# Four-layer modulated trunk of convolution, RWKV scan and attention layers

A Trainium2 kernel in Tile, and a series of changes to it. Each change is traced through the code, then its result is given.

The kernel runs a residual trunk over 768 tokens; every change lies in `rwkv_scan`, which handles eight pairs of heads (`NT` = 8) in two directions and 12 chunks of 64 tokens. `scan` is the serial recurrence of a pair in 72 steps, while `side(p)` spreads `load_inverse`, `inverse`, `values` and the first half of `inverse64` of the next pair, the second half of its own pair's `inverse64` and `centre` of the previous pair over 72 slots, each with an `early` and a `late` list. `tc.manual_schedule` keeps the tensor, vector, scalar and gpsimd engines in code order, and the framework adds the semaphores and hands out tile slots. In PSUM the tag `aux` has one slot, which `px`, `pv`, `gm` and `gv` share in turn. A tile's slot is free again only when every instruction that touches the tile has run.

## The inputs

The reference program's inputs, by name, type and shape:

~~~text
x: float32 [1, 512, 1024]
c: float32 [1, 1024]
ctx: float32 [1, 256, 1024]
c_ctx: float32 [1024]
norm_g: float32 [4, 1024]
mod_w: float32 [4, 1024, 3072]
mod_b: float32 [4, 3072]
conv_w_in: float32 [2, 1024, 3072]
conv_dw: float32 [2, 31, 1024]
conv_db: float32 [2, 1024]
conv_ln_g: float32 [2, 1024]
conv_ln_b: float32 [2, 1024]
conv_w_out: float32 [2, 1024, 1024]
rwkv_mu: float32 [1, 6, 1024]
rwkv_w_r: float32 [1, 1024, 1024]
rwkv_w_k: float32 [1, 1024, 1024]
rwkv_w_v: float32 [1, 1024, 1024]
rwkv_w_g: float32 [1, 1024, 1024]
rwkv_w0: float32 [1, 2, 1024]
rwkv_w1: float32 [1, 2, 1024, 64]
rwkv_w2: float32 [1, 2, 64, 1024]
rwkv_a0: float32 [1, 2, 1024]
rwkv_a1: float32 [1, 2, 1024, 64]
rwkv_a2: float32 [1, 2, 64, 1024]
rwkv_k_k: float32 [1, 1024]
rwkv_k_a: float32 [1, 1024]
rwkv_r_k: float32 [1, 16, 64]
rwkv_ln_g: float32 [1, 1024]
rwkv_ln_b: float32 [1, 1024]
rwkv_w_o: float32 [1, 1024, 1024]
attn_w_in: float32 [1, 1024, 6144]
attn_q_g: float32 [1, 128]
attn_k_g: float32 [1, 128]
attn_w_out: float32 [1, 2048, 1024]
final_g: float32 [1024]
~~~

## The kernel

This version passes the check below. Parts that the changes do not touch are left out, as marked.

~~~python
from contextlib import ExitStack
import numpy as np
import concourse.bass as bass
import concourse.tile as tile
from concourse import mybir
F32 = mybir.dt.float32
F32R = mybir.dt.float32r
AF = mybir.ActivationFunctionType
ALU = mybir.AluOpType
AX = mybir.AxisListType
PSUM = bass.MemoryType.PSUM
DRAM = bass.MemoryType.DRAM
D = 1024
P = 128
NT = D // P
CTX = 256
SEQ = 512
TOK = CTX + SEQ
CW = 31
PAD = CW // 2
DEPTH = 4
C_ID, C_ONE, C_BLK, C_TRI, C_MASK, C_END = 0, 128, 256, 384, 512, 640
def shape_constants():
# ... lines 24 to 30 left out
    c[:, C_MASK:C_MASK + P] = np.tile(m, (2, 1))
# ... lines 32 to 41 left out
class Trunk:
    def __init__(self, tc, I, out, upto=DEPTH, dumps=None):
        self.tc, self.nc, self.I, self.out = tc, tc.nc, I, out
        self.upto, self.dumps = upto, dumps or {}
    marks = None
    def mark(self, label):
        if self.marks is not None:
            self.marks.append((int(self.nc.get_next_instruction_name()[2:]), label))
    def vec(self, name, n=1):
        b = self.vbase[name]
        return self.VT[:, b:b + NT * n]
    def load_vectors(self, ctx):
        nc, tc, I = self.nc, self.tc, self.I
        rows = []
        def add(name, ap, n):
            rows.append((name, ap, n * NT))
# ... lines 58 to 74 left out
        self.VT = self.cp.tile([P, nt * P], F32, name="VT")
        self.vbase = {}
        with tc.tile_pool(name="vr", bufs=1) as vp, tc.tile_pool(name="vps", bufs=2, space=PSUM) as vps:
            VR = vp.tile([P, nt, P], F32, name="VR")
# ... lines 79 to 89 left out
            for t in range(nt):
                ps = vps.tile([P, P], F32, name="vps")
                nc.tensor.transpose(ps, VR[:, t, :], self.ident)
                nc.vector.tensor_copy(self.VT[:, t * P:(t + 1) * P], ps)
    def wload(self, src, kt, cols, lo_eng):
        nc = self.nc
        n = kt * cols
        raw = self.wp.tile([P, 1024], F32, tag="wraw", name="wraw")
        nc.sync.dma_start(raw[:, :n].rearrange("p (k c) -> p k c", c=cols),
                          src.rearrange("(k p) c -> p k c", p=P))
        hi = self.wp.tile([P, 1024], F32R, tag="whi", name="whi")
        nc.scalar.activation(hi[:, :n], raw[:, :n], AF.Copy)
        lo = self.wp.tile([P, 1024], F32R, tag="wlo", name="wlo")
# ... lines 103 to 105 left out
    def mm3(self, segs, w, x, kt, m0=0, m=P, k0=0, first=True, last=True):
        nc = self.nc
        (wh, wl), (xh, xl) = w, x
        for k in range(kt):
            for i, (a, b) in enumerate(((wh, xh), (wh, xl), (wl, xh))):
                for ps, ts in segs:
                    nc.tensor.matmul(ps, a[:, k, m0:m0 + m], b[k0 + k][:, ts],
                                     start=first and k == 0 and i == 0,
                                     stop=last and k == kt - 1 and i == 2)
    def modulation(self, i):
# ... lines 116 to 118 left out
        for n in range(6):
            ps = self.ps_s.tile([P, 512], F32, tag="sm", name="mps")
            for h in range(2):
                raw = self.mp.tile([P, 4, 512], F32, tag="mraw", name="mraw")
# ... lines 123 to 128 left out
            row = self.mp.tile([2, 512], F32, tag="mrow", name="mrow")
            nc.vector.tensor_copy(row, ps[0:2, :])
            pt = self.ps_s.tile([P, 512], F32, tag="sm", name="mpt")
# ... lines 132 to 142 left out
    def shift_c(self, i, m, s):
        return self.modT[i][:, m, s:s + 1]
    def gate_c(self, i, m, s):
        return self.modT[i][:, 16 + m, s:s + 1]
    def stat_begin(self, lat_only=False):
        self.stat_ps = self.ps_b.tile([P, 1024], F32, tag="big", name="stat")
        self.stat_segs = [(0, CTX, SEQ)] if lat_only else [(0, CTX, SEQ), (512, 0, CTX)]
    def stat_add(self, m):
        nc = self.nc
        sq = self.tp.tile([P, TOK], F32, tag="sq", name="sq")
        for o, t0, n in self.stat_segs:
            nc.scalar.activation(sq[:, t0:t0 + n], self.xs(m, o // 512), AF.Square)
            nc.tensor.matmul(self.stat_ps[:, o:o + n], self.mean_m, sq[:, t0:t0 + n],
                             start=(m == 0), stop=(m == NT - 1))
    def stat_end(self):
        nc = self.nc
        self.rpool = ExitStack()
        rp = self.rpool.enter_context(self.tc.tile_pool(name="rp", bufs=1, side="right"))
        self.R = R = rp.tile([P, TOK], F32, tag="R", name="R", bufs=1)
        for o, t0, n in self.stat_segs:
            nc.scalar.activation(R[:, t0:t0 + n], self.stat_ps[:, o:o + n], AF.Sqrt, bias=self.eps_n)
            nc.vector.reciprocal(R[:, t0:t0 + n], R[:, t0:t0 + n])
    def segs_of(self, lat_only):
        return [(0, CTX, SEQ)] if lat_only else [(0, CTX, SEQ), (1, 0, CTX)]
    def normed(self, i, R, lat_only):
        nc = self.nc
        out = []
        for m in range(NT):
            hh, hl = self.hhi[:, m, :], self.hlo[:, m, :]
            t = self.tp.tile([P, TOK], F32, tag="t", name="t")
# ... lines 173 to 179 left out
    def conv_layer(self, i, j, lat_only, filler):
# ... lines 181 to 195 left out
        with tc.tile_pool(name="cv", bufs=1) as cv, tc.tile_pool(name="cd", bufs=1, space=DRAM) as cd:
            SGD = [cd.tile([P, TOK], F32, name=f"SGD{m}", tag=f"SGD{m}") for m in range(NT)]
            Y = [cv.tile([P, nout], F32, name=f"Y{m}", tag=f"Y{m}") for m in range(NT)]
            hx = self.hx
            for m in range(NT):
                pss = []
                for part in (1, 0, 2):
                    w = self.wload(w_in[:, part * D + m * P: part * D + (m + 1) * P], NT, P, nc.gpsimd)
                    ps = self.ps_b.tile([P, 1024], F32, tag="big", name="cps")
# ... lines 205 to 208 left out
                th = cv.tile([P, 1024], F32, tag="th", name="th")
                nn = 512 + (0 if lat_only else CTX)
                nc.scalar.activation(th[:, :nn], pb[:, :nn], AF.Tanh, scale=0.5)
                yp = cv.tile([P, width], F32, tag="yp", name="yp", bufs=2)
# ... lines 213 to 219 left out
                sg = cv.tile([P, TOK], F32, tag="sg", name="sg", bufs=2)
# ... lines 221 to 227 left out
                a2 = cv.tile([P, nout], F32, tag="a2", name="a2")
                for q in range(npool):
# ... lines 230 to 233 left out
                    else:
                        a3 = cv.tile([P, nout], F32, tag="a3", name="a3")
# ... lines 236 to 245 left out
            pm = self.ps_b.tile([P, 1024], F32, tag="big", name="pm")
            pq = self.ps_b.tile([P, 1024], F32, tag="big", name="pq")
            for m in range(NT):
                sq = self.tp.tile([P, 783], F32, tag="sq", name="sqy")
# ... lines 250 to 258 left out
            mean = cv.tile([P, TOK], F32, tag="a2", name="mean")
            rs = cv.tile([P, TOK], F32, tag="a3", name="rs")
            m2 = self.tp.tile([P, TOK], F32, tag="t", name="m2")
# ... lines 262 to 266 left out
            for m in range(NT):
                z = self.tp.tile([P, TOK], F32, tag="t", name="z")
                sg = cv.tile([P, TOK], F32, tag="sg", name="sg2", bufs=2)
# ... lines 270 to 281 left out
    def out_proj(self, i, w_out, y, segs):
# ... lines 283 to 285 left out
        for m in range(NT):
            w = self.wload(w_out[:, m * P:(m + 1) * P], NT, P, nc.gpsimd)
            ps = self.ps_b.tile([P, 1024], F32, tag="big", name="ops")
# ... lines 289 to 297 left out
    def rwkv_layer(self, i, dr):
        nc, tc, I = self.nc, self.tc, self.I
        keep = lambda n: [dr.tile([P, TOK], F32, name=f"{n}{m}", tag=f"{n}{m}") for m in range(NT)]
        self.dv, self.dbv, self.dg, self.dy = (keep(n) for n in ("dv", "dbv", "dg", "dy"))
        self.dF = [dr.tile([P, 6, TOK], F32, name=f"dF{m}", tag=f"dF{m}") for m in range(NT)]
        self.dvar = dr.tile([2 * NT, TOK], F32, name="dvar", tag="dvar")
# ... lines 304 to 307 left out
        with tc.tile_pool(name="rk", bufs=1) as rk:
            self.T = [rk.tile([P, TOK], F32, name=f"T{d}", tag=f"T{d}") for d in range(2)]
# ... lines 310 to 314 left out
            self.MS = rk.tile([P, 4, NT], F32, name="MS")
# ... lines 316 to 321 left out
            self.KB = rk.tile([P, 2, NT], F32, name="KB")
            nc.vector.tensor_scalar(out=self.KB[:, 0, :], in0=ka, scalar1=-1.0, scalar2=2.0, op0=ALU.mult, op1=ALU.add)
            nc.vector.tensor_scalar(out=self.KB[:, 1, :], in0=ka, scalar1=0.5, scalar2=None, op0=ALU.mult)
            self.a0h = rk.tile([P, 2 * NT], F32, name="a0h")
# ... lines 326 to 336 left out
        with ExitStack() as c3:
            self.open_pools(c3)
            hp = c3.enter_context(tc.tile_pool(name="yp", bufs=1))
            yh = hp.tile([P, NT, TOK], F32R, name="yh")
            yl = hp.tile([P, NT, TOK], F32R, name="yl")
            rs = hp.tile([2 * NT, TOK], F32, name="rs")
# ... lines 343 to 346 left out
            sel = hp.tile([2 * NT, NT, P], F32, name="sel")
            nc.vector.tensor_copy(sel.rearrange("r m (a c) -> r (m a) c", c=64),
                                  self.ident[0:2 * NT, 0:2 * NT].unsqueeze(2).to_broadcast([2 * NT, 2 * NT, 64]))
            for m in range(NT):
                y = self.tp.tile([P, TOK], F32, tag="t", name="yt")
                nc.sync.dma_start(y, self.dy[m])
                g = self.tp.tile([P, 2, TOK], F32, tag="yg", name="yg")
                nc.sync.dma_start(g[:, 0, :], self.dbv[m])
                nc.sync.dma_start(g[:, 1, :], self.dg[m])
                pr = self.ps_b.tile([P, 1024], F32, tag="big", name="pr")
# ... lines 357 to 366 left out
    def rwkv_features(self, i, c1):
        nc, tc, I = self.nc, self.tc, self.I
        hp = c1.enter_context(tc.tile_pool(name="h1", bufs=1))
        self.mark("L1norm")
        W, MB = TOK + 3, 10
        H = [hp.tile([P, W], F32, name=f"H{m}", tag=f"H{m}") for m in range(NT)]
        XX = [hp.tile([P, W - 2], F32, name=f"XX{m}", tag=f"XX{m}") for m in range(NT)]
        segs = [(0, CTX + 1, CTX, SEQ), (1, 0, 0, CTX)]
        for m in range(NT):
# ... lines 376 to 382 left out
            t = self.tp.tile([P, 783], F32, tag="sq", name="nb")
# ... lines 384 to 389 left out
        fp = c1.enter_context(tc.tile_pool(name="f1", bufs=1))
        mu = self.vec("mu", 6)
        class Mix:
            def __init__(mx, n):
                mx.n, mx.h, mx.l = n, [], []
            def step(mx):
# ... lines 396 to 398 left out
                t = self.tp.tile([P, 783], F32, tag="mt", name="mt")
# ... lines 400 to 402 left out
                h = fp.tile([P, W - 2], F32R, tag="mh", name="mh", bufs=MB)
                nc.scalar.activation(h, t, AF.Copy)
                l = fp.tile([P, W - 2], F32R, tag="ml", name="ml", bufs=MB)
# ... lines 406 to 408 left out
            def all(mx):
                for _ in range(NT):
                    mx.step()
                return mx.h, mx.l
        self.mark("L1lora")
        def project(w, x):
            ps = self.ps_b.tile([P, 1024], F32, tag="big", name="pps")
            self.mm3([(ps[:, 0:CTX], slice(0, CTX)), (ps[:, 512:1024], slice(CTX + 1, CTX + 1 + SEQ))], w, x, NT)
            return ps
        psegs = [(0, 0, CTX), (512, CTX, SEQ)]
        def evac(dst, ps, f):
            for o, t0, n in psegs:
                f(dst[:, t0:t0 + n], ps[:, o:o + n], t0, n)
        def lora(x, name):
            wr = self.wp.tile([P, 1024], F32, tag="wraw", name="lraw")
            wv = wr.rearrange("p (k c) -> p k c", c=P)
            for d in range(2):
                nc.sync.dma_start(wv[:, :, 64 * d:64 * d + 64], I[name][0][d].rearrange("(k p) c -> p k c", p=P))
            hi = self.wp.tile([P, 1024], F32R, tag="whi", name="lhi")
            nc.scalar.activation(hi, wr, AF.Copy)
            lo = self.wp.tile([P, 1024], F32R, tag="wlo", name="llo")
            nc.vector.tensor_tensor(out=lo, in0=wr, in1=hi.bitcast(F32), op=ALU.subtract)
            return (hi.rearrange("p (k c) -> p k c", c=P), lo.rearrange("p (k c) -> p k c", c=P)), x
        def wcol(name, m):
            return self.wload(I[name][0][:, m * P:(m + 1) * P], NT, P, nc.vector)
# ... lines 434 to 447 left out
        HA, HB = slice(0, 64), slice(64, 128)
        m1, m4, mk, mv, mr, mg = (Mix(n) for n in (1, 4, 2, 3, 0, 5))
        A2 = fp.tile([P, D], F32, name="A2")
        nc.sync.dma_start(A2, I["rwkv_a2"][0].rearrange("d l c -> (d l) c"))
        AL = fp.tile([P, TOK], F32, name="AL")
# ... lines 453 to 465 left out
        def k_body(m, ps):
            k = self.tp.tile([P, TOK], F32, tag="t", name="k")
            evac(k, ps, lambda d, p, t0, n: nc.scalar.activation(d, p, AF.Copy))
            for n, h in ((1, HA), (0, HB)):
                nc.sync.dma_start(self.dF[m][h, n, :], k[h])
            kp = fp.tile([P, TOK], F32, tag="f0", name="kp", bufs=2)
            nc.gpsimd.tensor_scalar(out=kp, in0=k, scalar1=self.vec("k_k")[:, m:m + 1], scalar2=0.0, op0=ALU.mult, op1=ALU.add)
            sq = self.tp.tile([P, TOK], F32, tag="sq", name="ksq")
            nc.scalar.activation(sq, kp, AF.Square)
            return kp, sq
        def k_post(m, st):
            kp, sq = st
            pn = self.ps_b.tile([P, 1024], F32, tag="big", name="pn")
            rn = fp.tile([P, TOK], F32, tag="f1", name="rn")
# ... lines 480 to 488 left out
        def v_body(m, ps):
            v = self.tp.tile([P, TOK], F32, tag="t", name="v")
            evac(v, ps, lambda d, p, t0, n: nc.scalar.activation(d, p, AF.Copy))
            nc.sync.dma_start(self.dv[m], v)
            if m == 0:
                last()
        def none(m, st):
            pass
        phase("L1v", "rwkv_w_v", mv, mr, v_body, none, ahead)
        ahead = [wcol("rwkv_w_r", 0), wcol("rwkv_w_r", 1)]
        def r_body(m, ps):
            r = self.tp.tile([P, TOK], F32, tag="t", name="r")
# ... lines 501 to 503 left out
            for d in range(2):
                pa = self.ps_b.tile([P, 1024], F32, tag="big", name="pa")
                w = slice(64 * d, 64 * d + 64)
                t = fp.tile([P, TOK], F32, tag=f"f{d}", name=f"ta{d}", bufs=2 - d)
# ... lines 508 to 513 left out
            k = self.tp.tile([P, TOK], F32, tag="mt2", name="kl")
            for n, h in ((1, HA), (0, HB)):
                nc.sync.dma_start(k[h], self.dF[m][h, n, :])
            q = self.tp.tile([P, TOK], F32, tag="sq", name="q")
            nc.vector.scalar_tensor_tensor(out=q, in0=k, scalar=self.vec("r_k")[:, m:m + 1], in1=r, op0=ALU.mult, op1=ALU.mult)
            u = fp.tile([P, TOK], F32, tag="f2", name="u")
# ... lines 520 to 524 left out
        def r_post(m, q):
            pb = self.ps_b.tile([P, 1024], F32, tag="big", name="pb")
            v = self.tp.tile([P, TOK], F32, tag="mt2", name="vl")
            nc.sync.dma_start(v, self.dv[m])
            bv = fp.tile([P, TOK], F32, tag="f3", name="bv")
            for o, t0, n in psegs:
                nc.tensor.matmul(pb[:, o:o + n], self.blk, q[:, t0:t0 + n], start=True, stop=True)
                nc.vector.tensor_tensor(out=bv[:, t0:t0 + n], in0=pb[:, o:o + n], in1=v[:, t0:t0 + n], op=ALU.mult)
            nc.sync.dma_start(self.dbv[m], bv)
        last2 = phase("L1r", "rwkv_w_r", mr, mg, r_body, r_post, ahead)
        ahead = [wcol("rwkv_w_g", 0), wcol("rwkv_w_g", 1)]
        def g_body(m, ps):
            g = self.tp.tile([P, TOK], F32, tag="t", name="g")
            evac(g, ps, lambda d, p, t0, n: nc.scalar.activation(d, p, AF.Silu))
            nc.sync.dma_start(self.dg[m], g)
            if m == 0:
                last2()
        phase("L1g", "rwkv_w_g", mg, None, g_body, none, ahead)
    def rwkv_scan(self, c2):
        nc, tc = self.nc, self.tc
        C = 64
        HF = 384
        NQ = 6
        EH = -float(np.exp(-0.5))
        tr = c2.enter_context(tc.tile_pool(name="tr", bufs=1))
        sc = c2.enter_context(tc.tile_pool(name="scn", bufs=2))
        ds = c2.enter_context(tc.tile_pool(name="dsc", bufs=2, space=DRAM))
        ps = c2.enter_context(tc.tile_pool(name="pscan", bufs=1, space=PSUM))
        ident = self.ident
        A, B = slice(0, 64), slice(64, 128)
        self.mark("L1scan")
        RW = [sc.tile([P, P], F32, name=f"RW{d}{e}", tag=f"RW{d}{e}", bufs=1) for d in range(2) for e in range(2)]
# ... lines 557 to 560 left out
        ARP = sc.tile([P, NQ, 2 * P], F32, name="ARP", tag="ARP", bufs=1)
        nc.gpsimd.memset(ARP[A, :, P:], 0.0)
        nc.gpsimd.memset(ARP[B, :, 0:P], 0.0)
        V = [sc.tile([P, HF + 2 * C], F32, name=f"V{d}", tag=f"V{d}", bufs=1) for d in range(2)]
# ... lines 565 to 567 left out
        blk2 = sc.tile([P, 2], F32, name="blk2", tag="blk2", bufs=1)
        nc.vector.tensor_copy(blk2, self.blk64[:, ::C])
        def pieces(h, d):
            if d == 0:
                return [(0, h * HF, HF)]
            return [(0, CTX + HF, HF - CTX), (HF - CTX, 0, CTX)] if h == 0 else [(0, CTX, HF)]
        def sm(name, tag="sm", bufs=3):
            return ps.tile([P, 512], F32, tag=tag, name=name, bufs=bufs)
        def aux(name):
            return sm(name, "aux", 1)
        ch = lambda a: a.rearrange("p (q t) -> p q t", t=C)
        def feats(p, h, d, G):
            F = tr.tile([P, 5, HF], F32, tag="F", name="F")
# ... lines 581 to 596 left out
            sg = tr.tile([P, HF], F32, tag="sg", name="sg")
# ... lines 598 to 604 left out
            def slot(s):
                M = tr.tile([P, HF], F32, tag="M", name="M")
                nc.gpsimd.tensor_scalar(out=M, in0=F[:, 4, :], scalar1=self.MS[:, 2 * s + 1, p:p + 1],
                                        scalar2=self.MS[:, 2 * s, p:p + 1], op0=ALU.mult, op1=ALU.add)
                nc.gpsimd.tensor_tensor(out=F[:, s, :], in0=F[:, s, :], in1=M, op=ALU.mult)
            slot(0)
            yield
            Dt = tr.tile([P, NQ, C + 1], F32, tag="Dt", name="Dt")
            iD = tr.tile([P, HF], F32, tag="sg", name="iD")
# ... lines 614 to 618 left out
            G["A", h, d] = Ah = sc.tile([P, NQ, C], F32, tag="A", name="A", bufs=2)
            nc.gpsimd.tensor_tensor(out=Ah, in0=ch(fv[2]), in1=Dt[:, :, 0:C], op=ALU.mult)
            DC = sc.tile([P, NQ], F32, tag="DC", name="DC", bufs=11)
            nc.vector.tensor_copy(DC.unsqueeze(2), Dt[:, :, C:])
            yield
            R = sc.tile([P, NQ, C], F32, tag="R", name="R", bufs=11)
# ... lines 625 to 629 left out
            BK = tr.tile([P, NQ, 2, C], F32, tag="BK", name="BK")
# ... lines 631 to 634 left out
        def grams(p, h, d, G):
            BK = G["BK", h, d]
            GM = sc.tile([P, NQ, 2 * P], F32, tag="GM", name="GM", bufs=10)
            G["GM", h, d] = GM
            pg = {}
            def gram(u):
                if u % 2 == 0:
                    pg[u] = sm("pg").rearrange("p (e c) -> p e c", c=2 * P)
                nc.tensor.matmul(pg[u - u % 2][:, u % 2, :], BK[:, u].rearrange("p s t -> p (s t)"), ARP[:, u, :], start=True, stop=True)
            def mask(u):
                nc.vector.tensor_tensor(out=GM[:, u:u + 2, :].rearrange("p e (a c) -> p (e a) c", c=P),
                                        in0=pg[u].rearrange("p e (a c) -> p (e a) c", c=P),
                                        in1=self.mask.unsqueeze(1).to_broadcast([P, 4, P]), op=ALU.mult)
# ... lines 648 to 661 left out
            BKT = sc.tile([P, NQ, P], F32, tag="BKT", name="BKT", bufs=10)
            G["BKT", h, d] = BKT
            pt = {}
            def turn(u):
                pt[u] = sm("pt").rearrange("p (e c) -> p e c", c=P)
                for e in range(3):
                    nc.tensor.transpose(pt[u][:, e, :], BK[:, u + e].rearrange("p s t -> p (s t)"), ident)
            mask(4)
            u0 = (h * 2 + d) * NQ
            for hd, rows in ((0, A), (1, B)):
                r0, c0 = hd * C, hd * P
                nc.sync.dma_start(G["gw"][hd, u0:u0 + NQ].rearrange("u s t -> s u t"), GM[r0:r0 + 32, :, c0:c0 + C])
                nc.sync.dma_start(G["gn"][hd, u0:u0 + NQ].rearrange("u s t -> s u t"), GM[r0 + 32:r0 + C, :, c0 + 32:c0 + C])
                nc.sync.dma_start(GM[rows, :, c0:c0 + C], G["A", h, d][rows])
            turn(0)
            yield
            nc.scalar.activation(BKT[:, 0:3, :], pt[0][:, 0:3], AF.Copy)
            turn(3)
            yield
            nc.scalar.activation(BKT[:, 3:6, :], pt[3][:, 0:3], AF.Copy)
            yield
        def values(p, h, G):
            VT = sc.tile([P, 2, NQ, P], F32, tag="VT", name="VT", bufs=3)
            G["VT", h] = VT
            pend = None
            for d in range(2):
                if d == 0:
                    dst = V[d][:, C:C + HF]
                else:
                    Vr = tr.tile([P, HF], F32, tag="Vr", name="Vr")
                    dst = Vr
                for o, t0, w in pieces(h, d):
                    nc.sync.dma_start(dst[:, o:o + w], self.dv[p][:, t0:t0 + w])
            yield
            for d in range(2):
                for w0, n in ((0, 4), (4, 3)):
                    pt = aux("pv").rearrange("p (e c) -> p e c", c=P)
                    for e in range(n):
                        w = w0 + e
                        nc.tensor.transpose(pt[:, e, :], V[d][:, w * C:(w + 2) * C], ident)
                    yield
                    na = min(n, NQ - w0)
                    nc.vector.tensor_copy(VT[B, d, w0:w0 + na, 0:C], pt[B, 0:na, 0:C])
                    b0 = 1 if w0 == 0 else 0
                    nc.scalar.activation(VT[A, d, w0 + b0 - 1:w0 + n - 1, C:2 * C], pt[A, b0:n, C:2 * C], AF.Copy)
                    if d == 0 and w0 == 0:
                        nc.scalar.activation(V[1][:, C:C + HF], Vr[:, ::-1], AF.Copy)
                    yield
        def load_inverse(G):
            G["inst"] = inst = tr.tile([P, 32, 32], F32, tag="inst", name="inst", bufs=2)
            for hd in range(2):
                nc.sync.dma_start(inst[hd * 48:hd * 48 + 24], G["gw"][hd][:, :, 0:32])
                nc.sync.dma_start(inst[hd * 48 + 24:hd * 48 + 48], G["gn"][hd])
        def inverse(p, G):
            inst = G["inst"]
            Ti = tr.tile([P, 32, 32], F32, tag="Ti", name="Ti")
            nc.gpsimd.memset(Ti[0:96], 0.0)
            nc.gpsimd.memset(Ti[0:96].rearrange("p a b -> p (a b)")[:, ::33], 1.0)
            Tt = sc.tile([P, 24, C], F32, tag="Tt", name="Tt")
# ... lines 721 to 724 left out
            for j in range(31):
                n, c = 31 - j, j + 1
                tm = tr.tile([P, 256], F32, tag="tm", name="tm")
                o = tm[0:96, 0:n * c].rearrange("p (a b) -> p a b", b=c)
                nc.vector.tensor_tensor(out=o, in0=inst[0:96, j, j + 1:32].unsqueeze(2).to_broadcast([96, n, c]),
                                        in1=Ti[0:96, j, 0:c].unsqueeze(1).to_broadcast([96, n, c]), op=ALU.mult)
                yield
                nc.vector.tensor_tensor(out=Ti[0:96, j + 1:32, 0:c], in0=Ti[0:96, j + 1:32, 0:c], in1=o, op=ALU.add)
                yield
            nc.vector.tensor_copy(inst[0:96], Ti[0:96].rearrange("p a b -> p b a"))
            td = ds.tile([4, 24, 32, 32], F32, tag="td", name="td")
            ttd = ds.tile([4, 24, 32, 32], F32, tag="ttd", name="ttd")
            nc.sync.dma_start(td.rearrange("a u s t -> (a u) s t"), Ti[0:96])
            nc.sync.dma_start(ttd.rearrange("a u s t -> (a u) s t"), inst[0:96])
            TP = tr.tile([P, 24, 32], F32, tag="TP", name="TP")
            for hb in range(4):
                rows = slice(hb * 32, (hb + 1) * 32)
                if hb % 2 == 0:
                    nc.sync.dma_start(TP[rows], td[hb].rearrange("u s t -> s u t"))
                c0 = (hb % 2) * 32
                nc.sync.dma_start(Tt[rows, :, c0:c0 + 32], ttd[hb].rearrange("u s t -> s u t"))
            G["TP"] = TP
            LO = inst.rearrange("p a b -> p (a b)")[:, 0:24 * 32].rearrange("p (u t) -> p u t", t=32)
            for hd in range(2):
                nc.sync.dma_start(LO[hd * C:hd * C + 32], G["gw"][hd][:, :, 32:C].rearrange("u s t -> s u t"))
            G["LO"] = LO
            yield
        def inverse64(p, G):
            X = TP = G["TP"]
            Tt, LO = G["Tt"], G["LO"]
            px = {}
            def left(g):
                px[g] = aux("px")
                for u in range(12):
                    if u == 6:
                        yield
                    for r0 in (0, 64):
                        nc.tensor.matmul(px[g][r0 + 32:r0 + 64, u * 32:(u + 1) * 32],
                                         LO[r0:r0 + 32, g * 12 + u, :], TP[r0:r0 + 32, g * 12 + u, :],
                                         start=True, stop=True)
            def keep(g):
                for r0 in (32, 96):
                    r = slice(r0, r0 + 32)
                    nc.vector.tensor_copy(X[r, g * 12:g * 12 + 12, :], px[g][r, 0:384].rearrange("p (u c) -> p u c", c=32))
            def right(g):
                for u in range(12):
                    if u == 6:
                        yield
                    for r0 in (0, 64):
                        nc.tensor.matmul(px[g][r0:r0 + 32, u * 32:(u + 1) * 32], X[r0 + 32:r0 + 64, g * 12 + u, :],
                                         Tt[r0 + 32:r0 + 64, g * 12 + u, 32:64], start=True, stop=True)
            def store(g):
                for r0 in (0, 64):
                    r = slice(r0, r0 + 32)
                    nc.scalar.activation(Tt[r, g * 12:g * 12 + 12, 32:64], px[g][r, 0:384].rearrange("p (u c) -> p u c", c=32), AF.Copy)
            for g in range(2):
                yield from left(g)
                yield
                keep(g)
                yield
                yield from right(g)
                yield
                store(g)
                yield
        def scan(p, d, G):
            if d == 0:
                G["O"] = sc.tile([P, TOK], F32, tag="O", name="O")
            O, Tt = G["O"], G["Tt"]
            for i in range(12):
                h, q = divmod(i, NQ)
                VT, GM, R, BKT = (G["VT", h], *(G[n, h, d] for n in ("GM", "R", "BKT")))
                dc = G["DC", h, d][:, q:q + 1]
                hc = lambda hd: slice(hd * C, (hd + 1) * C)
                pc = ps.tile([P, 3, C], F32, tag=f"c{d}", name=f"c{d}")
                pO = ps.tile([P, C], F32, tag=f"o{d}", name=f"o{d}")
                for hd, own, oth in ((0, A, B), (1, B, A)):
                    rows = oth if i == 0 else slice(0, P)
                    nc.tensor.matmul(pc[own, 0, :], GM[rows, q, hd * P:hd * P + C], VT[rows, d, q, hc(hd)], start=True, stop=True)
                if i:
                    for hd, own in ((0, A), (1, B)):
                        nc.tensor.matmul(pO[own, :], VT[own, d, q, hc(hd)], R[own, q, :], start=True, stop=False)
                yield
                Z = sc.tile([P, C], F32, tag=f"Z{d}", name="Z", bufs=1)
                nc.scalar.activation(Z, pc[:, 0, :], AF.Copy)
                if 0 < i < 11:
                    SD = sc.tile([P, C], F32, tag=f"SD{d}", name="SD", bufs=1)
                    nc.scalar.activation(SD[A], VT[A, d, q, 0:C], AF.Copy, scale=dc[A])
                    nc.gpsimd.tensor_scalar(out=SD[B], in0=VT[B, d, q, C:2 * C], scalar1=dc[B], scalar2=0.0, op0=ALU.mult, op1=ALU.add)
                yield
                tu = (h * 2 + d) * NQ + q
                for own in (A, B):
                    nc.tensor.matmul(pc[own, 1, :], Tt[own, tu, :], Z[own], start=True, stop=True)
                yield
                nc.scalar.activation(VT[A, d, q, 0:C], pc[A, 1, :], AF.Copy)
                nc.scalar.activation(VT[B, d, q, C:2 * C], pc[B, 1, :], AF.Copy)
                yield
                if i < 11:
                    for hd, own in ((0, A), (1, B)):
                        nc.tensor.matmul(pc[own, 2, :], BKT[:, q, hc(hd)], VT[:, d, q, hc(hd)], start=True, stop=True)
                for hd, own in ((0, A), (1, B)):
                    nc.tensor.matmul(pO[own, :], VT[:, d, q, hc(hd)], GM[:, q, hd * P + C:(hd + 1) * P],
                                     start=i == 0, stop=True)
                yield
                if i < 11:
                    h2, q2 = divmod(i + 1, NQ)
                    for hd, own in ((0, A), (1, B)):
                        S = G["VT", h2][own, d, q2, hc(hd)]
                        if i == 0:
                            nc.vector.tensor_scalar(out=S, in0=pc[own, 2, :], scalar1=dc[own], scalar2=None, op0=ALU.mult)
                        else:
                            nc.vector.scalar_tensor_tensor(out=S, in0=pc[own, 2, :], scalar=dc[own], in1=SD[own],
                                                           op0=ALU.mult, op1=ALU.add)
                c0 = (i if d == 0 else (3 - i if i < 4 else 15 - i)) * C
                oc = O[:, c0:c0 + C] if d == 0 else O[:, c0:c0 + C][:, ::-1]
                if i in (0, 1, 4, 5, 6, 7):
                    nc.scalar.activation(oc, pO, AF.Copy)
                else:
                    nc.vector.tensor_tensor(out=oc, in0=pO, in1=oc, op=ALU.add)
                yield
        def centre(p, G):
            O = G["O"]
            n = CTX
            pm, sq = {}, {}
            os = [O[:, t * n:(t + 1) * n] for t in range(3)]
            def mean(t):
                pm[t] = aux("gm")
                nc.tensor.matmul(pm[t][:, :n], self.blk64, os[t], start=True, stop=True)
            def take(t):
                nc.vector.tensor_tensor(out=os[t], in0=os[t], in1=pm[t][:, :n], op=ALU.subtract)
            def square(t):
                sq[t] = tr.tile([P, n], F32, tag="osq", name="osq")
                nc.scalar.activation(sq[t], os[t], AF.Square)
            def var(t):
                pm[t] = aux("gv")
                nc.tensor.matmul(pm[t][0:2, :n], blk2, sq[t], start=True, stop=True)
            def keep(t):
                vr = tr.tile([2, n], F32, tag="vr", name="vr")
                nc.scalar.activation(vr, pm[t][0:2, :n], AF.Copy)
                nc.sync.dma_start(self.dvar[2 * p:2 * p + 2, t * n:(t + 1) * n], vr)
            for unit in ((mean, 0), (take, 0), (mean, 1), (take, 1, square, 0), (), (var, 0), (keep, 0, square, 1), (mean, 2),
                         (take, 2), (var, 1), (keep, 1, square, 2), (), (var, 2), (keep, 2)):
                for f, t in zip(unit[::2], unit[1::2]):
                    f(t)
                yield
            nc.sync.dma_start(self.dy[p], O)
            yield
        def named(g, label):
            while True:
                self.mark(label)
                try:
                    v = next(g)
                except StopIteration:
                    return
                yield v
        GS = [{} for _ in range(NT)]
        for p in range(NT):
            GS[p]["gw"] = ds.tile([2, 24, 32, C], F32, tag="gw", name="gw", bufs=3)
            GS[p]["gn"] = ds.tile([2, 24, 32, 32], F32, tag="gn", name="gn", bufs=3)
        quarters = [(p, h, d) for p in range(NT) for h in range(2) for d in range(2)]
        empty = lambda: iter(())
        fg = [named(feats(*q, GS[q[0]]), f"feats{n}") for n, q in enumerate(quarters)]
        gg = [named(grams(*q, GS[q[0]]), f"grams{n}") for n, q in enumerate(quarters)]
        FEATS = {1: 0, 3: 1, 5: 2, 7: 3, 9: 4, 10: 5, 12: 6, 16: 7, 17: 8}
        GRAMS = (2, 4, 6, 8, 10, 12, 13, 14, 15)
# ... lines 889 to 902 left out
        def side(p):
            nxt = 0 <= p + 1 < NT
            G = GS[p + 1] if nxt else None
            early, late = {}, {}
            def run(g, slots, plan):
                for s in slots:
                    plan.setdefault(s, []).append(lambda g=g: next(g, None))
            if nxt:
                iv = named(inverse(p + 1, G), f"inverse{p + 1}")
                late.setdefault(0, []).append(lambda: load_inverse(G))
                run(iv, [3], late)
                for k in range(62):
                    h = 8 + (k * 86) // 62
                    run(iv, [h // 2], early if h % 2 == 0 else late)
                run(iv, [52], late)
                run(named(values(p + 1, 0, G), f"values{p + 1}"), [10] + list(range(35, 43)), late)
                run(named(values(p + 1, 1, G), f"values{p + 1}"), [38] + list(range(46, 54)), late)
                i64 = G["i64"] = named(inverse64(p + 1, G), f"inverse64{p + 1}")
                run(i64, range(66, 72), late)
            if 0 <= p < NT:
                run(GS[p]["i64"], range(1, 19, 3), late)
            if 1 <= p < NT:
                run(named(centre(p - 1, GS[p - 1]), f"centre{p - 1}"), range(18, 34), late)
            for s in range(72):
                for plan in (early, late):
                    for f in plan.get(s, ()):
                        f()
                    yield
        LAG = 6
        with tc.manual_schedule(engines={nc.tensor.engine, nc.vector.engine, nc.scalar.engine, nc.gpsimd.engine}):
            X = stream()
            for _ in range(5 * 18):
                next(X)
            chain = {p: [named(scan(p, d, GS[p]), f"scan{p}") for d in range(2)] for p in range(NT)}
            for p in range(-1, NT + 1):
                Y = side(p)
                for s in range(72 if p < NT else LAG):
# ... lines 940 to 946 left out
                    next(Y)
            for _ in named(centre(NT - 1, GS[NT - 1]), f"centre{NT - 1}"):
                pass
    def open_x(self):
        self.xpool = ExitStack()
        self.xcpool = ExitStack()
        xp = self.xpool.enter_context(self.tc.tile_pool(name="xp", bufs=1, side="right"))
        self.xl = [xp.tile([P, SEQ], F32, name=f"xl{m}", tag=f"xl{m}") for m in range(NT)]
        xc = self.xcpool.enter_context(self.tc.tile_pool(name="xcp", bufs=1, side="right"))
        self.xc = [xc.tile([P, CTX], F32, name=f"xc{m}", tag=f"xc{m}") for m in range(NT)]
    def xs(self, m, s):
        return self.xc[m] if s else self.xl[m]
    def open_pools(self, c):
        self.ps_b = c.enter_context(self.tc.tile_pool(name="ps_b", bufs=3, space=PSUM))
        self.ps_s = c.enter_context(self.tc.tile_pool(name="ps_s", bufs=2, space=PSUM))
        self.wp = c.enter_context(self.tc.tile_pool(name="wp", bufs=3))
        self.tp = c.enter_context(self.tc.tile_pool(name="tp", bufs=2))
    def dump_x(self, name, s):
        if name not in self.dumps:
            return
        for m in range(NT):
            self.nc.sync.dma_start(self.dumps[name][m * P:(m + 1) * P, :], self.xs(m, s))
    def build(self, ctx):
        nc, tc, I = self.nc, self.tc, self.I
        self.cp = cp = ctx.enter_context(tc.tile_pool(name="const", bufs=1))
        C = cp.tile([P, C_END], F32, name="C")
# ... lines 973 to 975 left out
        self.mean_m = cp.tile([P, P], F32, name="mean_m")
        nc.vector.memset(self.mean_m, 1.0 / D)
        self.blk64 = cp.tile([P, P], F32, name="blk64")
        nc.vector.tensor_scalar(out=self.blk64, in0=self.blk, scalar1=1.0 / 64, scalar2=None, op0=ALU.mult)
        eps = cp.tile([P, 4], F32, name="eps")
# ... lines 981 to 983 left out
        self.modT = [cp.tile([P, 24, 2], F32, name=f"modT{i}", tag=f"modT{i}") for i in range(DEPTH)]
        self.gs = [cp.tile([P, NT, 2], F32, name=f"gs{i}", tag=f"gs{i}") for i in range(DEPTH)]
        self.load_vectors(ctx)
        self.sc = cp.tile([P, NT, 2], F32, name="sc")
# ... lines 988 to 993 left out
        with ExitStack() as c0:
            self.open_pools(c0)
            self.mp = c0.enter_context(tc.tile_pool(name="mp", bufs=2))
            hp = c0.enter_context(tc.tile_pool(name="hp", bufs=1))
            self.hhi = hp.tile([P, NT, TOK], F32R, name="hhi")
            self.hlo = hp.tile([P, NT, TOK], F32R, name="hlo")
            self.hx = ([self.hhi[:, m, :] for m in range(NT)], [self.hlo[:, m, :] for m in range(NT)])
            mod0 = self.modulation(0)
            with tc.tile_pool(name="xin", bufs=2) as xin:
                for t in range(TOK // P):
                    xt = xin.tile([P, D], F32, name="xt")
                    src = I["ctx"][0][t * P:(t + 1) * P, :] if t < 2 else I["x"][0][(t - 2) * P:(t - 1) * P, :]
                    nc.sync.dma_start(xt, src)
                    for g in range(2):
                        ps = self.ps_s.tile([P, 512], F32, tag="sm", name="xps")
# ... lines 1009 to 1021 left out
            def fill():
                for i in range(1, DEPTH):
                    yield from self.modulation(i)
# ... lines 1025 to 1029 left out
        with tc.tile_pool(name="dr", bufs=1, space=DRAM) as dr:
# ... lines 1031 to 1039 left out
        with ExitStack() as c3:
            self.open_pools(c3)
            hp = c3.enter_context(tc.tile_pool(name="hp", bufs=1))
            self.hhi = hp.tile([P, NT, TOK], F32R, name="hhi3")
            self.hlo = hp.tile([P, NT, TOK], F32R, name="hlo3")
# ... lines 1045 to 1047 left out
    def final(self, c3):
        nc, tc = self.nc, self.tc
        self.mark("final")
        fp = c3.enter_context(tc.tile_pool(name="fp", bufs=2))
        fg = fp.tile([P, D], F32, name="fg", bufs=1)
        nc.sync.dma_start(fg, self.I["final_g"].rearrange("(a d) -> a d", a=1).partition_broadcast(P).rearrange("p a d -> p (a d)"))
        for t in range(SEQ // P):
            ps = self.ps_b.tile([P, D], F32, tag="big", name="fps")
            for m in range(NT):
                nc.tensor.transpose(ps[:, m * P:(m + 1) * P], self.xl[m][:, t * P:(t + 1) * P], self.ident)
            o = fp.tile([P, D], F32, tag="fo", name="fo")
            ss = fp.tile([P, 2], F32, tag="ss", name="ss")
# ... lines 1060 to 1064 left out
    def attn_layer(self, i):
        nc, tc, I = self.nc, self.tc, self.I
        HD, QW, KVW = 128, 2048, 1024
        SCALE = HD ** -0.5
        w_in, w_out = I["attn_w_in"][0], I["attn_w_out"][0]
        with ExitStack() as c:
            self.ps_b = c.enter_context(tc.tile_pool(name="aps_b", bufs=2, space=PSUM))
            sm = c.enter_context(tc.tile_pool(name="aps_s", bufs=4, space=PSUM))
            hp = c.enter_context(tc.tile_pool(name="ah", bufs=1))
            self.mark("L2norm")
            self.hhi = hp.tile([P, NT, TOK], F32R, name="hhi2")
            self.hlo = hp.tile([P, NT, TOK], F32R, name="hlo2")
            hx = ([self.hhi[:, m, :] for m in range(NT)], [self.hlo[:, m, :] for m in range(NT)])
            with tc.tile_pool(name="atp", bufs=2) as self.tp:
# ... lines 1079 to 1082 left out
            self.wp = c.enter_context(tc.tile_pool(name="awp", bufs=2))
            self.tp = c.enter_context(tc.tile_pool(name="atq", bufs=1))
            cs = c.enter_context(tc.tile_pool(name="acs", bufs=1))
            ap = c.enter_context(tc.tile_pool(name="ap", bufs=1))
            tabs = {}
            with tc.tile_pool(name="agn", bufs=1) as gp:
                rt = gp.tile([P, 2, 4, HD], F32, name="rt")
                for n in range(2):
                    nc.sync.dma_start(rt[:, n], I["rope"][n].rearrange("(t p) d -> p t d", p=P))
                for nm in ("q", "k"):
                    g = cs.tile([P, HD], F32, name=f"g{nm}", tag=f"g{nm}")
                    nc.sync.dma_start(g, I[f"attn_{nm}_g"].partition_broadcast(P).rearrange("p a d -> p (a d)"))
                    sw = gp.tile([P, HD], F32, name=f"sw{nm}", tag=f"sw{nm}")
# ... lines 1096 to 1098 left out
                    for n, gg in ((0, g), (1, sw)):
                        t = cs.tile([P, 4, HD], F32, name=f"tab{nm}{n}", tag=f"tab{nm}{n}")
# ... lines 1101 to 1103 left out
            def project_tok(c0, toks):
                banks = [sm.tile([P, 2, 256], F32, tag="sm", name="pj") for _ in range((len(toks) + 1) // 2)]
# ... lines 1106 to 1116 left out
            def rms_heads(outs, raw, ss):
                for n, (o, t) in enumerate(outs):
                    nc.vector.tensor_copy(raw[:, n, :], o)
                    for hd in range(2):
                        j = ap.tile([P, HD], F32, tag="junk", name="junk", bufs=2)
                        nc.scalar.activation(j, o[:, hd * HD:(hd + 1) * HD], AF.Square, accum_out=ss[:, n, hd:hd + 1])
            def rope_to(raw, ss, n, lt, nm):
# ... lines 1124 to 1131 left out
                t1 = ap.tile([P, 2, HD], F32, tag="t1", name="t1")
                nc.vector.tensor_tensor(out=t1, in0=rv, in1=tabs[nm, 0][:, lt].unsqueeze(1).to_broadcast([P, 2, HD]), op=ALU.mult)
                t2 = ap.tile([P, 2, HD], F32, tag="t2", name="t2")
# ... lines 1135 to 1141 left out
            def split(hi, lo, src):
                nc.scalar.activation(hi, src, AF.Copy)
                nc.vector.tensor_tensor(out=lo, in0=src, in1=hi.bitcast(F32), op=ALU.subtract)
            def rstd(ss, n):
                nc.scalar.activation(ss[:, :n], ss[:, :n], AF.Sqrt, scale=1.0 / HD, bias=self.eps_n)
                nc.vector.reciprocal(ss[:, :n], ss[:, :n])
            for g in range(4):
                self.mark(f"L2kv{g}")
                outs = project_tok(QW + g * 256, range(6))
                rawk = ap.tile([P, 6, 256], F32, tag="rawk", name="rawk")
                ss = ap.tile([P, 6, 2], F32, tag="ssk", name="ssk")
                rms_heads(outs, rawk, ss)
                outs = project_tok(QW + KVW + g * 256, range(6))
                Vh = ap.tile([P, 6, 256], F32R, tag="Vh", name="Vh")
                Vl = ap.tile([P, 6, 256], F32R, tag="Vl", name="Vl")
# ... lines 1157 to 1161 left out
                Kh = ap.tile([P, 2, TOK], F32R, tag="Kh", name="Kh")
                Kl = ap.tile([P, 2, TOK], F32R, tag="Kl", name="Kl")
                for hd in range(2):
                    for t0, n in ((0, 4), (4, 2)):
                        pt = sm.tile([P, 4, P], F32, tag="sm", name="kt")
# ... lines 1167 to 1170 left out
                OGh = ap.tile([P, 4, SEQ], F32R, tag="OGh", name="OGh")
                OGl = ap.tile([P, 4, SEQ], F32R, tag="OGl", name="OGl")
# ... lines 1173 to 1175 left out
                def queries(kv):
                    outs = project_tok(g * 512 + kv * 256, range(2, 6))
                    rawq = ap.tile([P, 4, 256], F32, tag="rawq", name="rawq")
                    ss = ap.tile([P, 4, 2], F32, tag="ssq", name="ssq")
# ... lines 1180 to 1183 left out
                    for hd in range(2):
                        pt = sm.tile([P, 4, P], F32, tag="sm", name="qt")
                        for e in range(4):
                            nc.tensor.transpose(pt[:, e, :], rawq[:, e, hd * HD:(hd + 1) * HD], self.ident)
                        qh = ap.tile([P, SEQ], F32R, tag="qh", name="qh", bufs=2)
                        ql = ap.tile([P, SEQ], F32R, tag="ql", name="ql", bufs=2)
                        split(qh, ql, pt.rearrange("p a b -> p (a b)"))
                        heads[2 * kv + hd] = (qh, ql)
                def scores(n):
# ... lines 1193 to 1195 left out
                    for qt in range(4):
                        qs = slice(qt * P, (qt + 1) * P)
                        ps = self.ps_b.tile([P, 1024], F32, tag="big", name="sps")
# ... lines 1199 to 1201 left out
                        st = ap.tile([P, 4], F32, tag="st", name="st", bufs=4)
                        nc.vector.tensor_reduce(out=st[:, 0:1], in_=ps[:, :TOK], op=ALU.max, axis=AX.X)
                        nc.vector.tensor_scalar(out=st[:, 1:2], in0=st[:, 0:1], scalar1=-SCALE, scalar2=None, op0=ALU.mult)
                        p = ap.tile([P, TOK], F32, tag="P", name="Pm", bufs=4)
# ... lines 1206 to 1210 left out
                def attend(n, Pr):
                    kv = n // 2
                    w = self.wload(w_in[:, QW + 2 * KVW + (g * 4 + n) * HD:QW + 2 * KVW + (g * 4 + n + 1) * HD], NT, HD, nc.gpsimd)
                    pg = sm.tile([P, SEQ], F32, tag="sm", name="pgt")
                    self.mm3([(pg, slice(CTX, TOK))], w, hx, NT)
                    th = ap.tile([P, SEQ], F32, tag="th", name="th")
                    nc.scalar.activation(th, pg, AF.Tanh, scale=0.5)
                    nc.vector.scalar_tensor_tensor(out=th, in0=th, scalar=1.0, in1=pg, op0=ALU.add, op1=ALU.mult)
                    po = sm.tile([P, SEQ], F32, tag="sm", name="po")
                    for kt in range(6):
                        pt = sm.tile([P, 4, P], F32, tag="sm", name="ptp")
                        for qt in range(4):
                            nc.tensor.transpose(pt[:, qt, :], Pr[qt][:, kt * P:(kt + 1) * P], self.ident)
                        ph = ap.tile([P, SEQ], F32R, tag="ph", name="ph", bufs=2)
                        pl = ap.tile([P, SEQ], F32R, tag="pl", name="pl", bufs=2)
# ... lines 1226 to 1229 left out
                    og = ap.tile([P, SEQ], F32, tag="og", name="og")
# ... lines 1231 to 1243 left out
                for m2 in range(0, NT, 2):
                    w = self.wload(w_out[g * 512:(g + 1) * 512, m2 * P:(m2 + 2) * P], 4, 256, nc.gpsimd)
                    for e in range(2):
                        m = m2 + e
                        ps = sm.tile([P, SEQ], F32, tag="sm", name="pop")
# ... lines 1249 to 1255 left out
def trunk(tc, I, out, upto=DEPTH, dumps=None):
    with ExitStack() as ctx:
        t = Trunk(tc, I, out, upto, dumps)
        t.build(ctx)
        t.rpool.close()
        t.xcpool.close()
        t.xpool.close()
_INS = ['x', 'c', 'ctx', 'c_ctx', 'norm_g', 'mod_w', 'mod_b',
# ... lines 1264 to 1268 left out
def kernel(**inputs):
# ... lines 1270 to 1276 left out
    for name, a in given.items():
        arrays[f"in_{name}_dram"] = a
        I[name] = nc.dram_tensor(f"in_{name}_dram", a.shape, mybir.dt.from_np(a.dtype), kind="ExternalInput").ap()
    out = nc.dram_tensor("out_0_dram", (1, SEQ, D), F32, kind="ExternalOutput").ap()
# ... lines 1281 to 1285 left out
~~~

## The check

Each version is built for the chip and then run in the instruction-level simulator with its race detector on. The run must end, and the outputs must be finite and agree with the reference within bounds. A version can fail by a data race (a PSUM bank conflict among them), a semaphore race, a deadlock, NaN or inf, wrong values, a read of memory that it has not written, or a refusal by the build. The simulator fills memory that was never written with NaN and refuses most reads of bytes that still belong to an earlier tile. Tile gives a tile its slot at its first write; tiles of one tag take their slots in the order in which the code first writes them, while other ready work may be reordered; a deadlock over slots is found when the kernel is built.

## Change 1, to the kernel above

~~~diff
--- before.py
+++ after.py
@@ -708,7 +708,7 @@
                         nc.scalar.activation(V[1][:, C:C + HF], Vr[:, ::-1], AF.Copy)
                     yield
         def load_inverse(G):
-            G["inst"] = inst = tr.tile([P, 32, 32], F32, tag="inst", name="inst", bufs=2)
+            G["inst"] = inst = tr.tile([P, 32, 32], F32, tag="inst", name="inst")
             for hd in range(2):
                 nc.sync.dma_start(inst[hd * 48:hd * 48 + 24], G["gw"][hd][:, :, 0:32])
                 nc.sync.dma_start(inst[hd * 48 + 24:hd * 48 + 48], G["gn"][hd])
@@ -756,11 +756,10 @@
             def left(g):
                 px[g] = aux("px")
                 for u in range(12):
-                    if u == 6:
-                        yield
+                    GM = G["GM", g, u // 6]
                     for r0 in (0, 64):
                         nc.tensor.matmul(px[g][r0 + 32:r0 + 64, u * 32:(u + 1) * 32],
-                                         LO[r0:r0 + 32, g * 12 + u, :], TP[r0:r0 + 32, g * 12 + u, :],
+                                         GM[r0:r0 + 32, u % 6, r0 * 2 + 32:r0 * 2 + 64], TP[r0:r0 + 32, g * 12 + u, :],
                                          start=True, stop=True)
             def keep(g):
                 for r0 in (32, 96):
@@ -768,8 +767,6 @@
                     nc.vector.tensor_copy(X[r, g * 12:g * 12 + 12, :], px[g][r, 0:384].rearrange("p (u c) -> p u c", c=32))
             def right(g):
                 for u in range(12):
-                    if u == 6:
-                        yield
                     for r0 in (0, 64):
                         nc.tensor.matmul(px[g][r0:r0 + 32, u * 32:(u + 1) * 32], X[r0 + 32:r0 + 64, g * 12 + u, :],
                                          Tt[r0 + 32:r0 + 64, g * 12 + u, 32:64], start=True, stop=True)
@@ -777,14 +774,24 @@
                 for r0 in (0, 64):
                     r = slice(r0, r0 + 32)
                     nc.scalar.activation(Tt[r, g * 12:g * 12 + 12, 32:64], px[g][r, 0:384].rearrange("p (u c) -> p u c", c=32), AF.Copy)
-            for g in range(2):
-                yield from left(g)
-                yield
-                keep(g)
-                yield
-                yield from right(g)
-                yield
-                store(g)
+            left(0)
+            yield
+            keep(0)
+            left(1)
+            yield
+            keep(1)
+            right(0)
+            yield
+            store(0)
+            right(1)
+            yield
+            store(1)
+            yield
+        def place(p, h, G):
+            for d in range(2):
+                GM, AR = G["GM", h, d], G["AR", h, d]
+                for hd, rows in ((0, A), (1, B)):
+                    nc.scalar.activation(GM[rows, :, hd * P:hd * P + C], AR[rows, :, 0, :], AF.Copy)
                 yield
         def scan(p, d, G):
             if d == 0:
@@ -915,14 +922,11 @@
                     h = 8 + (k * 86) // 62
                     run(iv, [h // 2], early if h % 2 == 0 else late)
                 run(iv, [52], late)
-                run(named(values(p + 1, 0, G), f"values{p + 1}"), [10] + list(range(35, 43)), late)
+                run(named(values(p + 1, 0, G), f"values{p + 1}"), [0] + list(range(24, 32)), late)
                 run(named(values(p + 1, 1, G), f"values{p + 1}"), [38] + list(range(46, 54)), late)
-                i64 = G["i64"] = named(inverse64(p + 1, G), f"inverse64{p + 1}")
-                run(i64, range(66, 72), late)
-            if 0 <= p < NT:
-                run(GS[p]["i64"], range(1, 19, 3), late)
+                run(named(inverse64(p + 1, G), f"inverse64{p + 1}"), range(60, 72), late)
             if 1 <= p < NT:
-                run(named(centre(p - 1, GS[p - 1]), f"centre{p - 1}"), range(18, 34), late)
+                run(named(centre(p - 1, GS[p - 1]), f"centre{p - 1}"), range(8, 24), late)
             for s in range(72):
                 for plan in (early, late):
                     for f in plan.get(s, ()):
~~~

The change feeds `left` from `GM` in place of `LO`, reorders `inverse64`, gives `inst` one buffer, defines `place`, and moves side steps. Two things are to be checked: whether the `GM` block that `left` reads still holds the gram values after `grams` loads `G["A", h, d]` into `GM`, and whether `px[0]` and `px[1]` can both be live on the single `aux` slot.

`grams` issues `nc.sync.dma_start(GM[rows, :, c0:c0 + C], G["A", h, d][rows])`, which fills rows 0–63, columns 0–63, and rows 64–127, columns 128–191. `left` now reads `GM[r0:r0 + 32, u % 6, r0 * 2 + 32:r0 * 2 + 64]`: rows 0–31, columns 32–63, and rows 64–95, columns 160–191. Both blocks lie inside the overwritten part, and that load stands in the step that stores `gw`, ahead of `load_inverse`. So `left` would multiply by `A` in place of gram values, a fault that only a run could show.

The build comes first. In `side(-1)`, slot 60 runs `left(0)`, whose 24 matmuls take `px[0]` on the one `aux` slot. Slot 61 runs `keep(0)` and then `left(1)`, which asks for `px[1]`. `px[0]` is still to be written by `right(0)` in slot 62 and read by `store(0)` in slot 63.

The first matmul of `left(1)` waits for the slot; the slot waits for `store(0)`; `store(0)` waits for `right(0)`; `right(0)` is queued behind `left(1)` on the tensor engine. Nothing can move.

Verdict: it deadlocks.

Result: the version deadlocked.

~~~text
DeadlockException: Deadlock detected!
Tile F_7203 (needed by I-7204, InstDMACopy from kernel.py::582) is waiting for a slot of tag 'F' (without tag= or offset=, a tile's tag is its name) of pool 'tr' (bufs=1); all of that tag's slots are held by F_7025.
Tile px_7080 (needed by I-7081, InstMatmult from kernel.py::761) is waiting for a slot of tag 'aux' of pool 'pscan' (bufs=1); all of that tag's slots are held by px_7046.
Tile Vr_7712 (needed by I-7713, InstDMACopy from kernel.py::694) is waiting for a slot of tag 'Vr' (without tag= or offset=, a tile's tag is its name) of pool 'tr' (bufs=1); all of that tag's slots are held by Vr_7217.
If the tiles on a line above must be live at the same time, raise bufs= for their tag or give some of them another tag.
  line 1285, in kernel: with tile.TileContext(nc, schedule_with_timeline_sim=True) as tc:
~~~

## Change 2, to the kernel above

~~~diff
--- before.py
+++ after.py
@@ -708,7 +708,7 @@
                         nc.scalar.activation(V[1][:, C:C + HF], Vr[:, ::-1], AF.Copy)
                     yield
         def load_inverse(G):
-            G["inst"] = inst = tr.tile([P, 32, 32], F32, tag="inst", name="inst", bufs=2)
+            G["inst"] = inst = tr.tile([P, 32, 32], F32, tag="inst", name="inst")
             for hd in range(2):
                 nc.sync.dma_start(inst[hd * 48:hd * 48 + 24], G["gw"][hd][:, :, 0:32])
                 nc.sync.dma_start(inst[hd * 48 + 24:hd * 48 + 48], G["gn"][hd])
@@ -915,14 +915,11 @@
                     h = 8 + (k * 86) // 62
                     run(iv, [h // 2], early if h % 2 == 0 else late)
                 run(iv, [52], late)
-                run(named(values(p + 1, 0, G), f"values{p + 1}"), [10] + list(range(35, 43)), late)
+                run(named(values(p + 1, 0, G), f"values{p + 1}"), [0] + list(range(24, 32)), late)
                 run(named(values(p + 1, 1, G), f"values{p + 1}"), [38] + list(range(46, 54)), late)
-                i64 = G["i64"] = named(inverse64(p + 1, G), f"inverse64{p + 1}")
-                run(i64, range(66, 72), late)
-            if 0 <= p < NT:
-                run(GS[p]["i64"], range(1, 19, 3), late)
+                run(named(inverse64(p + 1, G), f"inverse64{p + 1}"), range(60, 72), late)
             if 1 <= p < NT:
-                run(named(centre(p - 1, GS[p - 1]), f"centre{p - 1}"), range(18, 34), late)
+                run(named(centre(p - 1, GS[p - 1]), f"centre{p - 1}"), range(8, 24), late)
             for s in range(72):
                 for plan in (early, late):
                     for f in plan.get(s, ()):
~~~

The change gives `inst` one buffer, runs all of `inverse64` in slots 60–71 of the preceding side, and moves `values(p + 1, 0, G)` and `centre` earlier. Two things are to be checked: whether the last read of `LO` in `left` is issued before `load_inverse` first writes the next `inst`, and whether `values`, `centre` and `inverse64` hold the single `aux` slot in turns that never interleave.

`inverse64` makes 12 steps, six per `g`, and `range(60, 72)` gives it 12 slots: `left(0)` in 60–61, `store(0)` in 65, `left(1)` in 66–67, `store(1)` in 71. `inverse` gets its last call in slot 52, so the loads of `TP` and `LO` stand before slot 60. `load_inverse` for the next pair runs in slot 0 of the next side, five slots after the last matmul on `LO`. Every access of the old `inst` thus precedes the first write of the new one in code order, and one buffer suffices. `Tt` is whole by slot 71, before that pair's `scan` starts.

`centre` uses `aux` in slots 8–21, and each `mean` meets its `take`, each `var` its `keep`, before the next tile. `values(p + 1, 0, G)` has slots 24–31 and `values(p + 1, 1, G)` 46–53, each `pv` copied out one step later. `px[0]` has 60–65 and `px[1]` 66–71. The ranges are disjoint, so no holder needs work behind its successor. With `LAG = 6`, `O` is complete by slot 5, before `mean(0)` in slot 8. The same overrun ends the reads of pair `p - 1`'s last `VT` by slot 5, so with `bufs=3` the first copy of `values(p + 1, 0, G)` into its `VT`, in slot 25, has a buffer beside the two of pair `p`.

Verdict: it passes the check.

Result: the version passed the check.

## Change 3, to the kernel above

~~~diff
--- before.py
+++ after.py
@@ -808,14 +808,14 @@
                 nc.scalar.activation(Z, pc[:, 0, :], AF.Copy)
                 if 0 < i < 11:
                     SD = sc.tile([P, C], F32, tag=f"SD{d}", name="SD", bufs=1)
-                    nc.scalar.activation(SD[A], VT[A, d, q, 0:C], AF.Copy, scale=dc[A])
-                    nc.gpsimd.tensor_scalar(out=SD[B], in0=VT[B, d, q, C:2 * C], scalar1=dc[B], scalar2=0.0, op0=ALU.mult, op1=ALU.add)
+                    for hd, own in ((0, A), (1, B)):
+                        nc.scalar.activation(SD[own], VT[own, d, q, hc(hd)], AF.Copy, scale=dc[own])
                 yield
                 tu = (h * 2 + d) * NQ + q
                 for own in (A, B):
                     nc.tensor.matmul(pc[own, 1, :], Tt[own, tu, :], Z[own], start=True, stop=True)
                 yield
-                nc.scalar.activation(VT[A, d, q, 0:C], pc[A, 1, :], AF.Copy)
+                nc.vector.tensor_copy(VT[A, d, q, 0:C], pc[A, 1, :])
                 nc.scalar.activation(VT[B, d, q, C:2 * C], pc[B, 1, :], AF.Copy)
                 yield
                 if i < 11:
~~~

The change computes both halves of `SD` on the scalar engine and moves the copy of `pc[A, 1, :]` into `VT` to the vector engine. Two things are to be checked: whether the read of `VT[A]` into `SD[A]` is ordered before the vector engine overwrites it, and whether the vector and scalar reads of `pc` are kept from colliding in one PSUM bank and quadrant.

The loop `for hd, own in ((0, A), (1, B))` reads `VT[own, d, q, hc(hd)]` in the second step of a trip; `nc.vector.tensor_copy(VT[A, d, q, 0:C], pc[A, 1, :])` writes that block in the fourth. Of that second step's results the write's matmul needs only `Z`, which the scalar engine makes before `SD`, so that chain alone does not cover the read. The framework records the read of `VT[A]` and makes the vector write wait for it. The read waits for nothing later, so the edge points forward in code order. `SD` has one buffer per direction and its last reader, `scalar_tensor_tensor`, stands in the trip's last step, ahead of the next trip's `SD`.

`pc` is 3 × 64 × 4 = 768 B in one bank per direction. The vector engine reads `pc[A, 1, :]`, partitions 0–63; the scalar engine reads `pc[B, 1, :]`, partitions 64–127. The Trainium skill's page "PSUM — Partial Sum Buffer" puts a collision at the same bank and the same 32-partition quadrant; these are quadrants 0–1 and 2–3. The earlier scalar read of `pc[:, 0, :]` into `Z` precedes the matmul that the vector copy waits for. Both places hold.

Verdict: it passes the check.

Result: the version passed the check.
